# A change to a kernel

A Trainium2 kernel in Tile for eight cores. Each change is traced through the code before it is run; then its result is given, and at the end why.

## The inputs

From the reference program:

~~~python
D_MODEL = 1024
BATCH = 1
SEQ = 512
DEPTH = 1
ATTN_HEADS = 8
HEAD_DIM = 64
ATTN_WIDTH = ATTN_HEADS * HEAD_DIM
IDX_HEADS = 8
IDX_DIM = 64
TOPK_MAX = 256
Q_BLOCK = 128
POOL_WINDOWS = (2, 4, 8, 16)
POOL_GROUPS = len(POOL_WINDOWS)
POOL_WIDTH = D_MODEL - ATTN_WIDTH
POOL_GROUP_DIM = POOL_WIDTH // POOL_GROUPS
REL_BUCKETS = 32
REL_MAX_DIST = 128
N_GROUPS = 4
EXPERTS_PER_GROUP = 8
N_EXPERTS = N_GROUPS * EXPERTS_PER_GROUP
TOP_K_INNER = 2
D_EXPERT = 256
LN_EPS = 1e-5
DEEPNORM_ALPHA = (2 * DEPTH) ** 0.25
DEEPNORM_BETA = (8 * DEPTH) ** -0.25
Q_OFF = 0
K_OFF = Q_OFF + ATTN_WIDTH
V_OFF = K_OFF + ATTN_WIDTH
IQ_OFF = V_OFF + ATTN_WIDTH
IK_OFF = IQ_OFF + IDX_HEADS * IDX_DIM
IW_OFF = IK_OFF + IDX_DIM
P_OFF = IW_OFF + IDX_HEADS
IN_WIDTH = P_OFF + POOL_WIDTH
kernel_name = 'hybrid_dsa_pool_hmoe_deepnorm'
_drawn_inputs = setup_float32
def setup_float32(seed: int = 0) -> dict:
    key = jax.random.key(0)
    ks = jax.random.split(key, 17)
    nrm = lambda k, shape, s: jax.random.normal(k, shape, jnp.float32) * s
    col_scale = jnp.ones((IN_WIDTH,), jnp.float32).at[V_OFF:IQ_OFF].set(DEEPNORM_BETA)
    return {
        'x': nrm(ks[0], (BATCH, SEQ, D_MODEL), 1.0),
        'w_in': nrm(ks[1], (DEPTH, D_MODEL, IN_WIDTH), D_MODEL ** -0.5) * col_scale,
        'w_pool': nrm(ks[2], (DEPTH, POOL_GROUPS, POOL_GROUP_DIM, POOL_GROUP_DIM), POOL_GROUP_DIM ** -0.5),
        'pool_scale': 1.0 + nrm(ks[3], (DEPTH, POOL_WIDTH), 0.05),
        'w_out': nrm(ks[4], (DEPTH, D_MODEL, D_MODEL), D_MODEL ** -0.5) * DEEPNORM_BETA,
        'rel_bias': nrm(ks[5], (REL_BUCKETS, ATTN_HEADS), 0.5),
        'ln1_g': 1.0 + nrm(ks[6], (DEPTH, D_MODEL), 0.05),
        'ln1_b': nrm(ks[7], (DEPTH, D_MODEL), 0.02),
        'w_r1': nrm(ks[8], (DEPTH, D_MODEL, N_GROUPS), D_MODEL ** -0.5),
        'b_r1': nrm(ks[9], (DEPTH, N_GROUPS), 0.01),
        'w_r2': nrm(ks[10], (DEPTH, D_MODEL, N_EXPERTS), D_MODEL ** -0.5),
        'b_r2': nrm(ks[11], (DEPTH, N_EXPERTS), 0.01),
        'w_gate': nrm(ks[12], (DEPTH, N_EXPERTS, D_MODEL, D_EXPERT), D_MODEL ** -0.5),
        'w_up': nrm(ks[13], (DEPTH, N_EXPERTS, D_MODEL, D_EXPERT), D_MODEL ** -0.5),
        'w_down': nrm(ks[14], (DEPTH, N_EXPERTS, D_EXPERT, D_MODEL), D_EXPERT ** -0.5) * DEEPNORM_BETA,
        'ln2_g': 1.0 + nrm(ks[15], (DEPTH, D_MODEL), 0.05),
        'ln2_b': nrm(ks[16], (DEPTH, D_MODEL), 0.02),
    }
def setup_float32(seed=0):
    import zlib
    import numpy as np
    out = dict(_drawn_inputs(seed))
    spreads = {}
    factors = {'pool_scale': 3.225, 'rel_bias': 2.778, 'b_r1': 29.891, 'b_r2': 8.0, 'ln2_b': 2.861}
    for name, (base, spread) in spreads.items():
        noise = np.random.default_rng([zlib.crc32(name.encode()), seed]).standard_normal(out[name].shape)
        drawn = base * np.exp(spread * noise) if base else spread * noise
        out[name] = __import__('jax').numpy.asarray(drawn.astype(out[name].dtype))
    for name, factor in factors.items():
        out[name] = (out[name] * factor).astype(out[name].dtype)
    return out
def setup_inputs():
    return {k: jnp.asarray(v).astype(jnp.bfloat16) for k, v in setup_float32(0).items()}
~~~

## The kernel

This version passes the check below.

~~~python
import math
from statistics import NormalDist
import ml_dtypes
import numpy as np
import concourse.bass as bass
from concourse import mybir
F = mybir.ActivationFunctionType
A = mybir.AluOpType
X = mybir.AxisListType.X
BF = mybir.dt.bfloat16
F32 = mybir.dt.float32
U32 = mybir.dt.uint32
I32 = mybir.dt.int32
ENG = mybir.EngineType
NEG = -1.0e30
LOW = -(2.0 ** 127)
ALPHA = 2.0 ** 0.25
EPS = 1e-5
GROUP = [list(range(8))]
CAP = 64
NIT = 4
def input_shard_spec():
    c = ("core_a", "core_b", "hbm")
    return {
        "x": (None, c, None),
        "w_gate": (None, c, None, None),
        "w_up": (None, c, None, None),
        "w_down": (None, c, None, None),
    }
def _rel_bucket(n):
    n = np.maximum(n, 0)
    nf = np.maximum(n, 1).astype(np.float32)
    large = 16 + (np.log(nf / np.float32(16)) / np.float32(math.log(8.0)) * np.float32(16)).astype(np.int32)
    large = np.minimum(large, 31)
    return np.where(n < 16, n, large)
def _consts():
    bf = ml_dtypes.bfloat16
    ident = np.eye(128, dtype=np.float32)
    jrev = np.zeros((128, 128), np.float32)
    dup = np.zeros((128, 128), np.float32)
    for a in range(2):
        for i in range(64):
            jrev[a * 64 + 63 - i, a * 64 + i] = 1.0
            dup[a * 64 + i, i] = dup[a * 64 + i, 64 + i] = 1.0
    strict = np.triu(np.ones((128, 128), np.float32), 1)
    iota = np.tile(np.arange(64, dtype=np.float32), (128, 1))
    strict -= 4096.0 * ident
    quad = np.tile(np.eye(32, dtype=np.float32), (4, 4)) / 1024.0
    cbf = np.concatenate([jrev, strict, quad], axis=1).astype(bf)
    thr = np.tile(np.arange(1, 9, dtype=np.float32) * CAP, (128, 1))
    cf = np.concatenate([iota - 4096.0, thr], axis=1)
    m = np.arange(1024)
    dist = 511 - m
    oh = np.zeros((33, 1024), np.float32)
    b = _rel_bucket(dist)
    for i in range(1024):
        oh[b[i] if dist[i] >= 0 else 32, i] = 1.0
    band = np.zeros((8, 128, 3, 128), np.float32)
    caus = np.zeros((8, 128, 512), np.float32)
    row = np.zeros((8, 128, 26), np.float32)
    nd = NormalDist()
    for r in range(8):
        w = (2, 4, 8, 16)[r // 2]
        for o in range(128):
            for kind in range(3):
                cnt = min(o + 1, w) if kind == 0 else w
                for s in range(o - cnt + 1, o + 1):
                    if kind < 2 and s >= 0:
                        band[r, s, kind, o] += 1.0 / cnt
                    if kind == 2 and s < 0:
                        band[r, 128 + s, kind, o] += 1.0 / cnt
                if kind < 2:
                    band[r, o, kind, o] -= 1.0
        for i in range(128):
            q = 64 * r + i % 64
            caus[r, i, q + 1:] = NEG
            n = q + 1
            row[r, i, 10:26] = np.arange(16)
            if n <= 128:
                row[r, i, 0:4] = (0.0, 0.0, -1.0e29, n)
            else:
                row[r, i, 0:4] = (1.0, nd.inv_cdf(1.0 - 124.0 / n), 0.0, 128.0)
                z = nd.inv_cdf(1.0 - 124.0 / n)
                row[r, i, 4:4 + NIT] = 0.8 * 0.75 ** np.arange(NIT) / (n * nd.pdf(z))
    return (np.concatenate([ident, dup], axis=1).astype(bf), cbf, cf.astype(np.float32), oh.astype(bf), band.reshape(8, 128, 384).astype(bf),
            caus.astype(bf), row)
def kernel(tc, ins, outs):
    nc = tc.nc
    PE, V, S, G = nc.tensor, nc.vector, nc.scalar, nc.gpsimd
    id_np, cbf_np, cf_np, oh_np, band_np, caus_np, row_np = _consts()
    id_d = nc.inline_tensor(id_np, name="id_const")
    cbf_d = nc.inline_tensor(cbf_np, name="cbf_const")
    cf_d = nc.inline_tensor(cf_np, name="cf_const")
    oh_d = nc.inline_tensor(oh_np, name="oh_const")
    band_d = nc.inline_tensor(band_np, name="band_const")
    caus_d = nc.inline_tensor(caus_np, name="caus_const")
    row_d = nc.inline_tensor(row_np, name="row_const")
    tab_d = nc.dram_tensor("tab_scratch", [8, 1024], BF)
    win = ins["w_in"][0].rearrange("(k p) n -> p k n", p=128)
    wout = ins["w_out"][0].rearrange("(k p) n -> p k n", p=128)
    xs_in = ins["x"][0]
    out = outs[0][0]
    with tc.sbuf_pool(name="s", bufs=1) as sp, tc.psum_pool(name="p", bufs=1) as pp, tc.manual_schedule(
        engines={ENG.PE, ENG.Activation, ENG.DVE, ENG.SP}
    ):
        def sb(name, shape, dt=BF, tag=None):
            return sp.tile(shape, dt, name=name, tag=tag or name)
        def ps(shape, dt=F32, tag="b"):
            return pp.tile(shape, dt, name="bank", tag=tag, bufs={"b": 3, "L": 4, "w": 1}[tag])
        wz = sb("wz", [128, 512])
        V.memset(wz[:], 0.0)
        p_warm = ps([128, 512], tag="w")
        def warm(n, w=256):
            for _ in range(n * 512 // w):
                PE.matmul(p_warm[:, 0:w], lhsT=wz[:, 0:128], rhs=wz[:, 0:w], start=True, stop=True)
        warm(7, 128)
        xin = sb("xin", [64, 1024])
        idd = sb("idd", [128, 256])
        ident = idd[:, 0:128]
        dup = idd[:, 128:256]
        w_ik = sb("w_ik", [128, 8, 72])
        w_iq = sb("w_iq", [128, 8, 512])
        cbf = sb("cbf", [128, 384])
        cf = sb("cf", [128, 72], F32)
        ohc = sb("ohc", [33, 1024])
        rbx = sb("rbx", [33, 8])
        wk = sb("wk", [128, 8, 128])
        wq = sb("wq", [128, 8, 64])
        wvu = sb("wvu", [128, 8, 2, 64])
        caus = sb("caus", [128, 512])
        row = sb("row", [128, 26], F32)
        band = sb("band", [128, 3, 128])
        bias = sb("bias", [128, 4, 512])
        w_o = sb("w_o", [128, 8, 1024])
        xr = sb("xr", [128, 512])
        wpl = sb("wpl", [64, 8, 128])
        pscale = sb("pscale", [128, 4])
        wr = sb("wr", [128, 2, 4, 40])
        wr1 = sb("wr1", [128, 2, 4, 4])
        wr2 = sb("wr2", [128, 2, 4, 32])
        br = sb("br", [1, 40])
        gb = sb("gb", [128, 2, 512])
        gq = sb("gq", [128, 2, 256])
        wgu = sb("wgu", [128, 4, 2, 8, 256])
        wd = sb("wd", [128, 4, 2, 1024])
        loads = []
        def load(o, i, depth=3):
            d = nc.sync.dma_start(out=o, in_=i, allow_slow_non_contiguous=True)
            if len(loads) >= depth:
                tc.add_manual_dep(
                    d.ins, loads[-depth].ins.name,
                    mybir.DependencyInfo(mybir.DependencyClass.Sync, mybir.DependencyReason.DATA),
                    reason="bounded queue depth",
                )
            loads.append(d)
            return d
        V.memset(rbx[:], NEG)
        nc.sync.dma_start(out=xin[:], in_=xs_in[:, :])
        S.dma_start(out=idd[:], in_=id_d[:, :])
        load(w_ik[:], win[:, :, 2048:2120])
        load(w_iq[:, :, 0:256], win[:, :, 1536:1792])
        load(w_iq[:, :, 256:512], win[:, :, 1792:2048])
        S.dma_start(out=ohc[:], in_=oh_d[:, :])
        S.dma_start(out=rbx[0:32, :], in_=ins["rel_bias"][:, :])
        S.preload_act_table(F.Exp)
        pid = nc.sync.partition_id()
        load(caus[:], caus_d[bass.ds(pid, 1), :, :].rearrange("o p f -> (o p) f"))
        load(row[:], row_d[bass.ds(pid, 1), :, :].rearrange("o p f -> (o p) f"))
        pr2 = (pid // 2) * 128
        load(wk[:], win[:, :, bass.ds(pr2 + 512, 128)])
        load(wq[:], win[:, :, bass.ds(pid * 64, 64)])
        load(wvu[:, :, 0, :], win[:, :, bass.ds(pid * 64 + 1024, 64)])
        load(wvu[:, :, 1, :], win[:, :, bass.ds(pid * 64 + 2120, 64)])
        jrev = cbf[:, 0:128]
        strict = cbf[:, 128:256]
        iota = cf[:, 0:64]
        thr = cf[:, 64:72]
        ones = sb("ones", [128, 128])
        onesf = sb("onesf", [1, 128], F32)
        pairm = sb("pairm", [128, 128], F32)
        quadm = sb("quadm", [128, 128], F32)
        G.memset(ones[:], 1.0)
        G.memset(onesf[:], 1.0)
        pidP = PE.partition_id()
        onec = sb("onec", [128, 1], F32)
        V.memset(onec[:], 1.0)
        halfc = sb("halfc", [128, 1], F32)
        V.memset(halfc[:], 0.5)
        nhalf = sb("nhalf", [128, 1], F32)
        V.memset(nhalf[:], -0.5)
        qblk = sb("qblk", [128, 4, 128])
        iqblk = sb("iqblk", [128, 4, 128])
        G.memset(iqblk[:], 0.0)
        G.memset(qblk[:], 0.0)
        epsr = sb("epsr", [1, 2], F32)
        V.memset(epsr[:], 0.0)
        V.memset(epsr[:, 1:2], EPS)
        top2 = sb("top2", [64, 8], F32)
        V.memset(top2[:], 3.0e38)
        V.memset(br[:], NEG)
        V.memset(wr[:], 0.0)
        xd = sb("xd", [128, 8, 2, 64])
        p_x = ps([128, 8, 64], BF)
        for k in range(8):
            PE.transpose(p_x[:, k, :], xin[:, k * 128:(k + 1) * 128], ident[0:64, 0:64])
        V.tensor_copy(xd[:, :, 0, :], p_x[:])
        S.activation(xd[:, :, 1, :], p_x[:], F.Copy)
        ikT = sb("ikT", [128, 64])
        xA = sb("xA", [128, 8, 512])
        ikA = sb("ikA", [128, 512])
        ks = sb("ks", [128, 256])
        kA = sb("kA", [128, 8, 256])
        qs = sb("qs", [64, 512])
        qA = sb("qA", [64, 8, 64])
        vs = sb("vs", [128, 4, 64])
        us = sb("us", [128, 4, 64])
        vA = sb("vA", [128, 8, 256])
        pls = sb("pls", [64, 512])
        plA = sb("plA", [64, 8, 64])
        with tc.collective(
            replica_groups=GROUP, shared_outs=[ikA[:], xA[:], kA[:], qA[:], vA[:], plA[:]], sems=6
        ) as cc:
            s_ik, s_x, s_k, s_q, s_v, s_pl = cc.sems
            p_ik = ps([128, 64])
            for a in range(2):
                for k in range(8):
                    PE.matmul(p_ik[a * 64:a * 64 + 64, :], lhsT=w_ik[:, k, 0:64], rhs=xd[:, k, 0, :], start=(k == 0), stop=(k == 7))
            V.tensor_copy(ikT[:], p_ik[:])
            i1 = cc.remote_dma_broadcast_einops(ikA[:].rearrange("p (r f) -> p r f", r=8), ikT[:], remote_sem=s_ik, repeat="R p f -> S p R f")
            i2 = cc.remote_dma_broadcast_einops(
                xA[:].rearrange("p k (r f) -> p k r f", r=8), xd[:, :, 0, :], remote_sem=s_x, repeat="R p k f -> S p k R f")
            def iq_half(h):
                p_iq = ps([128, 2, 64], tag="L")
                for j in (2 * h, 2 * h + 1):
                    for k in range(8):
                        PE.matmul(p_iq[:, j - 2 * h, :], lhsT=w_iq[:, k, j * 128:(j + 1) * 128], rhs=xd[:, k, 0, :], start=(k == 0), stop=(k == 7))
                jj = slice(2 * h, 2 * h + 2)
                S.activation(iqblk[0:64, jj, 0:64], p_iq[0:64], F.Copy)
                V.tensor_copy(iqblk[64:128, jj, 64:128], p_iq[64:128])
            iq_half(0)
            p_iw = ps([128, 8])
            for k in range(8):
                PE.matmul(p_iw[:], lhsT=xd[:, k, :, :].rearrange("p a f -> p (a f)"), rhs=w_ik[:, k, 64:72], start=(k == 0), stop=(k == 7))
            iw = sb("iw", [128, 4], F32)
            for a in range(2):
                pr = slice(a * 64, a * 64 + 64)
                V.tensor_copy(iw[pr, :], p_iw[pr, :].rearrange("p (j a) -> p a j", a=2)[:, a, :])
            wdiag = sb("wdiag", [128, 4, 128])
            V.tensor_tensor(wdiag[:], dup.unsqueeze(1).to_broadcast([128, 4, 128]), iw[:].unsqueeze(2).to_broadcast([128, 4, 128]), op=A.mult)
            warm(2)
            iq_half(1)
            cc.wait_inc(s_ik, i1, acquire=[ikA[:]])
            relu = sb("relu", [128, 4, 512])
            for j in range(4):
                p_d = ps([128, 512], tag="L")
                PE.matmul(p_d[:], lhsT=iqblk[:, j, :], rhs=ikA[:], start=True, stop=True)
                if j % 2:
                    V.tensor_scalar(relu[:, j, :], p_d[:], 0.0, None, op0=A.max)
                else:
                    S.activation(relu[:, j, :], p_d[:], F.Relu)
            tab = sb("tab", [8, 1024])
            for hf in range(2):
                p_t = ps([8, 512])
                PE.matmul(p_t[:], lhsT=rbx[:], rhs=ohc[:, hf * 512:(hf + 1) * 512], start=True, stop=True)
                S.activation(tab[:, hf * 512:(hf + 1) * 512], p_t[:], F.Copy)
            S.dma_start(out=tab_d[:, :], in_=tab[:])
            off = 448 - pid * 64
            def toep(head0, nh, step):
                base = tab_d[head0:head0 + 1, bass.ds(off, 512)]
                return bass.AP(tensor=base.tensor, offset=base.offset, ap=[[1, 64], [step * 1024, nh], [1, 512]])
            wo_k = [4, 5, 6, 7, 0, 1, 2, 3]
            def wo_load(n):
                for _ in range(n):
                    k = wo_k.pop(0)
                    load(w_o[:, k, :], wout[:, k, :])
            wo_load(1)
            for a in range(2):
                load(bias[a * 64:(a + 1) * 64, :, :], toep(a, 4, 2))
            nc.sync.dma_start(out=band[:].rearrange("p a b -> p (a b)"), in_=band_d[bass.ds(pid, 1), :, :].rearrange("o p f -> (o p) f"))
            nc.sync.dma_start(out=wpl[:], in_=ins["w_pool"][0].rearrange("g (a c) d -> c (g a) d", a=2))
            nc.sync.dma_start(out=pscale[:], in_=ins["pool_scale"][0].rearrange("(g d) -> d g", d=128), allow_slow_non_contiguous=True)
            nc.sync.dma_start(out=cbf[:], in_=cbf_d[:, :])
            p_s = ps([128, 512])
            for j in range(4):
                PE.matmul(p_s[:], lhsT=wdiag[:, j, :], rhs=relu[:, j, :], start=(j == 0), stop=False, skip_group_check=True)
            st6 = sb("st6", [128, 6], F32)
            mv = sb("mv", [128, 2], F32)
            sig = sb("sig", [128, 1], F32)
            t = sb("t", [128, 1], F32)
            dn = sb("dn", [128, NIT], F32)
            V.bn_stats(st6[:], p_s[:])
            V.bn_aggr(mv[:], st6[:])
            G.tensor_tensor(sig[:], mv[:, 1:2], halfc[:], op=A.pow)
            G.tensor_scalar(pairm[:], dup, 1.0 / 1024.0, None, op0=A.mult)
            V.scalar_tensor_tensor(t[:], mv[:, 0:1], row[:, 0:1], row[:, 2:3], op0=A.mult, op1=A.add)
            cc.wait_inc(s_x, i2, acquire=[xA[:]])
            tok4 = (pidP % 2) * 256
            PE.matmul(p_s[:], lhsT=ident, rhs=caus[:], start=False, stop=True, skip_group_check=True)
            xb = sb("xb", [128, 512])
            S.activation(xb[:], p_s[:], F.Copy)
            p_k = ps([128, 256], tag="L")
            for k in range(8):
                PE.matmul(p_k[:], lhsT=wk[:, k, :], rhs=xA[:, k, bass.ds(tok4, 256)], start=(k == 0), stop=(k == 7))
            S.activation(ks[:], p_k[:], F.Copy)
            i3 = cc.remote_dma_broadcast_einops(kA[:], ks[:], remote_sem=s_k, repeat="R p f -> S p R f")
            p_q = ps([64, 512], tag="L")
            for k in range(8):
                PE.matmul(p_q[:], lhsT=wq[:, k, :], rhs=xA[:, k, :], start=(k == 0), stop=(k == 7))
            S.activation(qs[:], p_q[:], F.Copy, scale=0.125)
            i3q = cc.remote_dma_broadcast_einops(qA[:], qs[:], remote_sem=s_q, rearrange="R p (S f) -> S p R f")
            p_vu = ps([128, 4, 128])
            for tt in range(4):
                for k in range(8):
                    PE.matmul(p_vu[:, tt, :], lhsT=xA[:, k, tt * 128:(tt + 1) * 128], rhs=wvu[:, k, :, :].rearrange("p a f -> p (a f)"), start=(k == 0), stop=(k == 7))
            vs_done = S.activation(vs[:], p_vu[:, :, 0:64], F.Copy)
            S.activation(us[:], p_vu[:, :, 64:128], F.Copy)
            warm(3)
            i4 = cc.remote_dma_broadcast_einops(vA[:], vs[:].rearrange("p t f -> p (t f)"), remote_sem=s_v, repeat="R p f -> S p R f")
            def gated(d, gate):
                tc.add_manual_dep(
                    d.ins, gate.ins.name,
                    mybir.DependencyInfo(mybir.DependencyClass.Sync, mybir.DependencyReason.DATA),
                    reason="exchange first",
                )
            def gated_wo(n, gate):
                n0 = len(loads)
                wo_load(n)
                gated(loads[n0], gate)
            junk = sb("junk", [128, 512])
            cnt = sb("cnt", [128, NIT + 1], F32)
            tm = sb("tm", [128, 1], F32)
            V.scalar_tensor_tensor(t[:], sig[:], row[:, 1:2], t[:], op0=A.mult, op1=A.add)
            V.tensor_scalar(dn[:], row[:, 4:4 + NIT], sig[:], None, op0=A.mult)
            for n in range(NIT):
                c = cnt[:, n:n + 1]
                V.tensor_scalar(junk[:], xb[:], t[:], 0.0, op0=A.is_ge, op1=A.add, accum_out=c)
                V.scalar_tensor_tensor(tm[:], dn[:, n:n + 1], -121.0, t[:], op0=A.mult, op1=A.add)
                V.scalar_tensor_tensor(t[:], c, dn[:, n:n + 1], tm[:], op0=A.mult, op1=A.add)
            ind = sb("ind", [128, 512], F32)
            m = sb("m", [128, 1], F32)
            c = cnt[:, NIT:NIT + 1]
            y = sb("y", [128, 512], F32)
            pen = sb("pen", [128, 16], F32)
            v8 = sb("v8", [128, 16], F32)
            v8b = sb("v8b", [128, 16], F32)
            mb = sb("mb", [128, 512])
            bad = sb("bad", [128, 2], F32)
            V.tensor_scalar(ind[:], p_s[:], t[:], 0.0, op0=A.is_ge, op1=A.add, accum_out=c)
            V.scalar_tensor_tensor(y[:], ind[:], LOW, p_s[:], op0=A.mult, op1=A.add)
            V.tensor_tensor(m[:], row[:, 3:4], c, op=A.subtract)
            V.max(v8[:, 0:8], y[:])
            V.tensor_scalar(pen[:], row[:, 10:26], m[:], LOW, op0=A.is_ge, op1=A.mult)
            V.tensor_scalar(bad[:, 0:1], m[:], 16.5, None, op0=A.is_gt)
            V.scalar_tensor_tensor(v8b[:, 0:8], v8[:, 0:8], LOW / 2, pen[:, 0:8], op0=A.max, op1=A.add)
            V.scalar_tensor_tensor(bad[:, 1:2], m[:], -0.5, bad[:, 0:1], op0=A.is_lt, op1=A.add)
            p_fl = ps([1, 1])
            PE.matmul(p_fl[:], lhsT=bad[:, 1:2], rhs=onec[:], start=True, stop=True)
            fl = sb("fl", [1, 1], I32)
            S.activation(fl[:], p_fl[:], F.Copy)
            V.match_replace(ind[:], v8b[:, 0:8], y[:], LOW)
            V.max(v8[:, 8:16], ind[:])
            V.scalar_tensor_tensor(v8b[:, 8:16], v8[:, 8:16], LOW / 2, pen[:, 8:16], op0=A.max, op1=A.add)
            V.match_replace(y[:], v8b[:, 8:16], ind[:], LOW)
            fv = nc.values_load(fl[0:1, 0:1], engines=(ENG.DVE,), min_val=0, max_val=128)
            V.tensor_scalar(mb[:], y[:], -1.0e38, NEG, op0=A.is_gt, op1=A.mult)
            p_pl = ps([64, 4, 128])
            for o in range(4):
                PE.matmul(p_pl[:, o, :], lhsT=us[:, o, :], rhs=band[:, 0 if o == 0 else 1, :], start=True, stop=(o == 0))
                if o:
                    PE.matmul(p_pl[:, o, :], lhsT=us[:, o - 1, :], rhs=band[:, 2, :], start=False, stop=True)
            pls_done = S.activation(pls[:], p_pl[:].rearrange("p a b -> p (a b)"), F.Copy)
            i5 = cc.remote_dma_broadcast_einops(plA[:], pls[:], remote_sem=s_pl, rearrange="R p (S f) -> S p R f")
            def small(o, i):
                nc.sync.dma_start(out=o, in_=i, allow_slow_non_contiguous=True)
            def spread(j, n):
                base = ins[n][0:1, :]
                if j < 2:
                    small(gb[:, j, :], bass.AP(tensor=base.tensor, offset=base.offset, ap=[[512, 2], [0, 64], [1, 512]]))
                else:
                    small(gq[:, j - 2, :], bass.AP(tensor=base.tensor, offset=base.offset, ap=[[256, 4], [0, 32], [1, 256]]))
            wo_load(2)
            gated_wo(1, pls_done)
            small(cf[:], cf_d[:, :])
            small(br[:, 0:4], ins["b_r1"][:, :])
            small(br[:, 8:40], ins["b_r2"][:, :])
            wo_load(1)
            small(xr[0:64, :], xs_in[:, 0:512])
            wo_load(1)
            small(xr[64:128, :], xs_in[:, 512:1024])
            wo_load(1)
            spread(0, "ln1_g")
            wo_load(1)
            spread(1, "ln1_b")
            moe_loads = []
            for e in range(4):
                for m, n in ((0, "w_gate"), (1, "w_up")):
                    src = ins[n][0][e].rearrange("(k p) n -> p k n", p=128)
                    for h in range(2):
                        moe_loads.append((wgu[:, e, m, 4 * h:4 * h + 4], src[:, 4 * h:4 * h + 4]))
            for h in range(2):
                for e in range(4):
                    src = ins["w_down"][0][e].rearrange("(k p) n -> p k n", p=128)
                    moe_loads.append((wd[:, e, :, h * 512:(h + 1) * 512], src[:, :, h * 512:(h + 1) * 512]))
            def moe_load(n, gate=None):
                for _ in range(n):
                    d = load(*moe_loads.pop(0), depth=4)
                    if gate is not None:
                        gated(d, gate)
            moe_load(1)
            small(wr1[:], ins["w_r1"][0].rearrange("(h p k) n -> p h k n", h=2, k=4))
            moe_load(1)
            small(wr2[:], ins["w_r2"][0].rearrange("(h p k) n -> p h k n", h=2, k=4))
            moe_load(1)
            spread(2, "ln2_g")
            moe_load(1)
            spread(3, "ln2_b")
            moe_load(4)
            p_l = [ps([128, 512], tag="L") for _ in range(4)]
            for j in range(4):
                PE.matmul(p_l[j][:], lhsT=jrev, rhs=bias[:, j, :], start=True, stop=False, skip_group_check=True)
            cc.wait_inc(s_k, i3, acquire=[kA[:]])
            cc.wait_inc(s_q, i3q, acquire=[qA[:]])
            for a in range(2):
                pr = slice(a * 64, a * 64 + 64)
                S.activation(qblk[pr, :, a * 64:a * 64 + 64], qA[:].rearrange("p (j a) f -> p a j f", a=2)[:, a], F.Copy)
            for j in range(4):
                PE.matmul(p_l[j][:], lhsT=qblk[:, j, :], rhs=kA[:, 2 * j:2 * j + 2, :].rearrange("p t f -> p (t f)"), start=False, stop=True, skip_group_check=True)
            cc.wait_inc(s_v, i4, acquire=[vA[:]])
            cc.wait_inc(s_pl, i5, acquire=[plA[:]])
        catT = sb("catT", [128, 8, 64])
        with tc.If(fv > 0):
            m8 = sb("m8", [128, 8], F32)
            V.tensor_copy(y[:], p_s[:])
            with tc.tile_critical(name="topk"):
                with V.Fori(0, 16):
                    V.max(m8[:], y[:])
                    V.match_replace(y[:], m8[:], y[:], LOW)
            V.tensor_scalar(mb[:], y[:], -1.0e38, NEG, op0=A.is_gt, op1=A.mult)
        lg = sb("lg", [128, 4, 512], F32)
        P = sb("P", [128, 4, 512])
        nmax = sb("nmax", [128, 4], F32)
        den = sb("den", [128, 4], F32)
        rden = sb("rden", [128, 4], F32)
        dg = sb("dg", [128, 4, 128])
        PT = sb("PT", [128, 4, 4, 128])
        def soft1(j):
            V.tensor_tensor_reduce(lg[:, j, :], p_l[j][:], mb[:], -1.0, 3.0e38, A.add, A.min, nmax[:, j:j + 1])
            S.activation(P[:, j, :], lg[:, j, :], F.Exp, scale=-1.0, bias=nmax[:, j:j + 1], accum_out=den[:, j:j + 1])
        def soft2(*js):
            for j in js:
                V.reciprocal(rden[:, j:j + 1], den[:, j:j + 1])
            for j in js:
                V.tensor_scalar(dg[:, j, :], ident, rden[:, j:j + 1], None, op0=A.mult)
        def trans(j):
            p_t = ps([128, 4, 128], tag="L")
            for tt in range(4):
                PE.matmul(p_t[:, tt, :], lhsT=P[:, j, tt * 128:(tt + 1) * 128], rhs=dg[:, j, :], start=True, stop=True)
            return p_t
        def evac(j, p_t, dve):
            if dve:
                V.tensor_copy(PT[:, j], p_t[:])
            else:
                S.activation(PT[:, j], p_t[:], F.Copy)
        def pv(j):
            p_av = ps([128, 64])
            for a in range(2):
                h = 2 * j + a
                for tt in range(4):
                    PE.matmul(p_av[a * 64:a * 64 + 64, :], lhsT=vA[:, h, tt * 64:(tt + 1) * 64], rhs=PT[:, j, tt, a * 64:a * 64 + 64], start=(tt == 0), stop=(tt == 3), skip_group_check=True)
            return p_av
        def cat(j, p_av):
            V.tensor_copy(catT[:, j, :], p_av[:])
        def oproj(j):
            for hf in range(2):
                PE.matmul(p_o[hf * 64:hf * 64 + 64, :], lhsT=catT[:, j, :], rhs=w_o[:, j, hf * 512:(hf + 1) * 512], start=False, stop=(j == 3), skip_group_check=True)
        for j in range(3):
            soft1(j)
        warm(2)
        p_m = ps([128, 4, 64])
        for g in range(4):
            for a in range(2):
                PE.matmul(p_m[:, g, :], lhsT=wpl[:, 2 * g + a, :], rhs=plA[:, 2 * g + a, :], start=(a == 0), stop=(a == 1))
        V.tensor_tensor(catT[:, 4:8, :], p_m[:], pscale[:].unsqueeze(2).to_broadcast([128, 4, 64]), op=A.mult)
        soft2(0)
        soft1(3)
        p_o = ps([128, 512])
        def pool_o(k, first=False):
            for hf in range(2):
                PE.matmul(p_o[hf * 64:hf * 64 + 64, :], lhsT=catT[:, k, :], rhs=w_o[:, k, hf * 512:(hf + 1) * 512], start=first, stop=False, skip_group_check=True)
        pool_o(4, True)
        t0 = trans(0)
        soft2(1)
        pool_o(5)
        t1 = trans(1)
        evac(0, t0, True)
        evac(1, t1, False)
        pool_o(6)
        a0 = pv(0)
        soft2(2, 3)
        t2 = trans(2)
        t3 = trans(3)
        evac(2, t2, False)
        evac(3, t3, True)
        S.preload_act_table(F.Sqrt)
        pool_o(7)
        a1 = pv(1)
        cat(0, a0)
        oproj(0)
        cat(1, a1)
        a2 = pv(2)
        oproj(1)
        cat(2, a2)
        a3 = pv(3)
        oproj(2)
        cat(3, a3)
        oproj(3)
        G.tensor_copy(wr[:, :, :, 0:4], wr1[:])
        G.tensor_copy(wr[:, :, :, 8:40], wr2[:])
        def ln_a(res, parts, w, mat, nm, wn=0):
            yy = sb("yy" + nm, [128, w], F32)
            sq = sb("sq" + nm, [128, w])
            n = len(parts)
            st = sb("st" + nm, [128, 2 * n], F32)
            p_st = ps([128, 2])
            warm(wn)
            PE.matmul(p_st[:], lhsT=onesf[:], rhs=epsr[:], start=True, stop=False)
            for h, p_y in enumerate(parts):
                hs = slice(h * w // n, (h + 1) * w // n)
                V.scalar_tensor_tensor(yy[:, hs], res[:, hs], ALPHA, p_y, op0=A.mult, op1=A.add, accum_out=st[:, 2 * h:2 * h + 1])
                if h == 1:
                    V.scalar_tensor_tensor(sq[:, hs], yy[:, hs], 1.0, yy[:, hs], op0=A.mult, op1=A.mult, accum_out=st[:, 2 * h + 1:2 * h + 2])
                else:
                    S.activation(sq[:, hs], yy[:, hs], F.Square, accum_out=st[:, 2 * h + 1:2 * h + 2])
                PE.matmul(p_st[:], lhsT=mat, rhs=st[:, 2 * h:2 * h + 2], start=False, stop=(h == n - 1))
            return yy, p_st
        def ln_b(yy, p_st, w, g, nm):
            mv = sb("lmv" + nm, [128, 2], F32)
            ssq = sb("ssq" + nm, [128, 1], F32)
            sd = sb("sd" + nm, [128, 1], F32)
            u1 = sb("u1" + nm, [128, w], F32)
            V.tensor_copy(mv[:], p_st[:])
            S.activation(ssq[:], p_st[:, 0:1], F.Square)
            S.activation(sd[:], ssq[:], F.Sqrt, scale=-1.0, bias=mv[:, 1:2])
            V.scalar_tensor_tensor(u1[:], yy[:], mv[:, 0:1], g, op0=A.subtract, op1=A.mult)
            return sd, u1
        def ln_c(sd, u1, b, o):
            V.reciprocal(sd[:], sd[:])
            return V.scalar_tensor_tensor(o, u1[:], sd[:], b, op0=A.mult, op1=A.add)
        hb = sb("hb", [128, 512])
        yy, p_st = ln_a(xr[:], [p_o[:, 0:256], p_o[:, 256:512]], 512, pairm[:], "1", 2)
        warm(7)
        rs, u1 = ln_b(yy, p_st, 512, gb[:, 0, :], "1")
        S.preload_act_table(F.Exp)
        hb_done = ln_c(rs, u1, gb[:, 1, :], hb[:])
        hA = sb("hA", [128, 4, 1024])
        cA = sb("cA", [128, 4, 4])
        recv = sb("recv", [128, 2, 8, 256], tag="xA")
        oA = sb("oA", [128, 2, 8, 256], tag="w_iq")
        yp = sb("yp", [128, 4, 1024], tag="w_o")
        with tc.collective(replica_groups=GROUP, shared_outs=[hA[:], cA[:], recv[:], oA[:]], sems=7) as cc:
            s_h0, s_h1, s_c, s_y0, s_y1, s_o0, s_o1 = cc.sems
            s_y, s_o = (s_y0, s_y1), (s_o0, s_o1)
            j0 = cc.remote_dma_broadcast_einops(hA[:, :, 0:512], hb[0:64, :], remote_sem=s_h0, repeat="R (t i) f -> S (R i) t f", sizes=dict(t=4, i=16))
            j1 = cc.remote_dma_broadcast_einops(hA[:, :, 512:1024], hb[64:128, :], remote_sem=s_h1, repeat="R (t i) f -> S (R i) t f", sizes=dict(t=4, i=16))
            hT = sb("hT", [128, 2, 4, 64])
            p_h = ps([128, 4, 128], BF)
            for k in range(4):
                PE.transpose(p_h[:, k, :], hb[:].rearrange("p (j k) -> p k j", k=4)[:, k, :], ident)
            V.tensor_copy(hT[:].rearrange("p h c t -> p c h t"), p_h[:].rearrange("p c (h t) -> p c h t", h=2))
            p_r = ps([64, 40])
            PE.matmul(p_r[:], lhsT=ones[0:1, 0:64], rhs=br[:], start=True, stop=False)
            for k in range(8):
                PE.matmul(p_r[:], lhsT=hT[:, k // 4, k % 4, :], rhs=wr[:, k // 4, k % 4, :], start=False, stop=(k == 7))
            warm(14)
            gm = sb("gm", [64, 8], F32)
            gi = sb("gi", [64, 8], U32)
            V.max_with_indices(gm[:], gi[:], p_r[:, 0:8])
            gif = sb("gif", [64, 1], F32)
            V.tensor_copy(gif[:], gi[:, 0:1])
            gpen = sb("gpen", [64, 4], F32)
            V.tensor_scalar(gpen[:], row[0:64, 10:14], gif[:], NEG, op0=A.not_equal, op1=A.mult)
            lsel = sb("lsel", [64, 32], F32)
            V.tensor_tensor(lsel[:].rearrange("p (g e) -> p g e", g=4), p_r[:, 8:40].rearrange("p (g e) -> p g e", g=4), gpen[:].unsqueeze(2).to_broadcast([64, 4, 8]), op=A.add)
            em = sb("em", [64, 8], F32)
            V.max(em[:], lsel[:])
            nem = sb("nem", [64, 1], F32)
            V.tensor_scalar(nem[:], em[:, 0:1], -1.0, None, op0=A.mult)
            V.tensor_copy(top2[:, 0:2], em[:, 0:2])
            ngm = sb("ngm", [64, 1], F32)
            V.tensor_scalar(ngm[:], gm[:, 0:1], -1.0, None, op0=A.mult)
            E = sb("E", [64, 32], F32)
            S.activation(E[:], lsel[:], F.Exp, bias=nem[:])
            eg = sb("eg", [64, 4], F32)
            seg = sb("seg", [64, 1], F32)
            S.activation(eg[:], p_r[:, 0:4], F.Exp, bias=ngm[:], accum_out=seg[:])
            S.preload_act_table(F.Silu)
            mrk = sb("mrk", [64, 32], F32)
            V.match_replace(mrk[:], top2[:], lsel[:], LOW)
            cw = sb("cw", [64, 32], F32)
            sw = sb("sw", [64, 1], F32)
            V.scalar_tensor_tensor(cw[:], mrk[:], LOW / 2, E[:], op0=A.is_lt, op1=A.mult, accum_out=sw[:])
            V.tensor_tensor(sw[:], sw[:], seg[:], op=A.mult)
            rw = sb("rw", [64, 1], F32)
            V.reciprocal(rw[:], sw[:])
            cmb = sb("cmb", [64, 32])
            cmb_done = V.tensor_scalar(cmb[:], cw[:], rw[:], None, op0=A.mult)
            moe_load(len(moe_loads), cmb_done)
            j2 = cc.remote_dma_broadcast_einops(cA[:], cmb[:], remote_sem=s_c, rearrange="R (t i) (S e) -> S (R i) t e", sizes=dict(t=4, i=16, e=4))
            cc.wait_inc(s_h0, j0, acquire=[hA[:, :, 0:512]])
            cc.wait_inc(s_h1, j1, acquire=[hA[:, :, 512:1024]])
            cc.wait_inc(s_c, j2, acquire=[cA[:]])
            msk = sb("msk", [128, 4, 4])
            V.tensor_scalar(msk[:], cA[:], 0.0, None, op0=A.is_gt)
            p_c = ps([128, 5, 4])
            for tt in range(4):
                for tp in range(tt + 1):
                    PE.matmul(p_c[:, tt, :], lhsT=strict if tp == tt else ones, rhs=msk[:, tp, :], start=(tp == 0), stop=(tp == tt))
            for tp in range(4):
                PE.matmul(p_c[:, 4, :], lhsT=ones, rhs=msk[:, tp, :], start=(tp == 0), stop=(tp == 3))
            posf = sb("posf", [128, 4, 4], F32)
            mx = sb("mx", [1, 1], F32)
            nj = sb("nj", [1, 8], F32)
            nxf = sb("nxf", [1, 1], F32)
            nxi = sb("nxi", [1, 1], I32)
            D = sb("D", [128, 4, 4, CAP])
            xg = sb("xg", [128, 8, 4 * CAP])
            wsl = sb("wsl", [128, 2], F32)
            DT = sb("DT", [128, 2, 4, 128])
            ys = sb("ys", [128, 2, 1024])
            sg = [sb("sg%d" % e, [128, 2, CAP], F32) for e in range(4)]
            aT = [sb("aT%d" % e, [128, 2, CAP]) for e in range(4)]
            yx = sb("yx", [128, 4, 1024], tag="lg")
            for tt in range(4):
                V.tensor_tensor(D[:, tt], iota.unsqueeze(1).to_broadcast([128, 4, CAP]), p_c[:, tt, :].unsqueeze(2).to_broadcast([128, 4, CAP]), op=A.is_equal)
            V.tensor_reduce(mx[:], p_c[0:1, 4, :], axis=X, op=A.max)
            V.tensor_scalar(nj[:], thr[0:1, :], mx[:], 0.0, op0=A.is_lt, op1=A.add, accum_out=nxf[:])
            V.tensor_scalar(nxf[:], nxf[:], 4.0, None, op0=A.mult)
            V.tensor_copy(nxi[:], nxf[:])
            V.tensor_copy(posf[:], p_c[:, 0:4, :])
            def gather(kks, acts):
                p_gs = [ps([128, 2, 4 * CAP], tag="L") for _ in kks]
                for tt in range(4):
                    for kk, p_g in zip(kks, p_gs):
                        for b in range(2):
                            k = kk * 2 + b
                            PE.matmul(p_g[:, b, :], lhsT=hA[:, tt, k * 128:(k + 1) * 128], rhs=D[:, tt].rearrange("p e c -> p (e c)"), start=(tt == 0 and b == 0), stop=(tt == 3), skip_group_check=True)
                for kk, p_g, act in zip(kks, p_gs, acts):
                    if act:
                        S.activation(xg[:, kk * 2:kk * 2 + 2, :], p_g[:], F.Copy)
                    else:
                        V.tensor_copy(xg[:, kk * 2:kk * 2 + 2, :], p_g[:])
            gather((0, 1), (True, True))
            nx = nc.values_load(nxi[0:1, 0:1], engines=(ENG.PE, ENG.Activation, ENG.DVE, ENG.Pool, ENG.SP), min_val=0, max_val=32)
            D2 = sb("D2", [128, 4, CAP])
            Dw = sb("Dw", [128, 4, CAP])
            xr2 = sb("xr2", [CAP, 1024], tag="plA")
            xg2 = sb("xg2", [128, 8, CAP], tag="kA")
            DT2 = sb("DT2", [CAP, 4, 128], tag="P")
            ys2 = sb("ys2", [CAP, 1024], tag="relu")
            sg2 = sb("sg2", [CAP, 256], F32)
            ar2 = sb("ar2", [CAP, 256])
            aT2 = sb("aT2", [128, 2, CAP])
            with tc.If(nx > 0):
                V.memset(yx[:], 0.0)
                with tc.For_i(0, nx) as i:
                    e = i % 4
                    pe = posf[:, :, bass.ds(e, 1)]
                    V.tensor_scalar(pe, pe, -float(CAP), None, op0=A.add)
                    V.tensor_tensor(D2[:], iota.unsqueeze(1).to_broadcast([128, 4, CAP]), pe.to_broadcast([128, 4, CAP]), op=A.is_equal)
                    V.tensor_tensor(Dw[:], D2[:], cA[:, :, bass.ds(e, 1)].to_broadcast([128, 4, CAP]), op=A.mult)
                    for hf in range(2):
                        p_g = ps([CAP, 512], tag="L")
                        for tt in range(4):
                            PE.matmul(p_g[:], lhsT=D2[:, tt, :], rhs=hA[:, tt, hf * 512:(hf + 1) * 512], start=(tt == 0), stop=(tt == 3))
                        V.tensor_copy(xr2[:, hf * 512:(hf + 1) * 512], p_g[:])
                    p_t = ps([128, 8, CAP], BF)
                    for k in range(8):
                        PE.transpose(p_t[:, k, :], xr2[:, k * 128:(k + 1) * 128], ident[0:CAP, 0:CAP])
                    V.tensor_copy(xg2[:], p_t[:])
                    p_f = ps([CAP, 2, 256], tag="L")
                    for mm in range(2):
                        for k in range(8):
                            PE.matmul(p_f[:, mm, :], lhsT=xg2[:, k, :], rhs=wgu[:, bass.ds(e, 1), mm, k, :].rearrange("p o f -> p (o f)"), start=(k == 0), stop=(k == 7))
                    S.activation(sg2[:], p_f[:, 0, :], F.Silu)
                    V.tensor_tensor(ar2[:], sg2[:], p_f[:, 1, :], op=A.mult)
                    p_t = ps([128, 2, CAP], BF)
                    for f in range(2):
                        PE.transpose(p_t[:, f, :], ar2[:, f * 128:(f + 1) * 128], ident[0:CAP, 0:CAP])
                    V.tensor_copy(aT2[:], p_t[:])
                    p_t = ps([CAP, 4, 128], BF)
                    for tt in range(4):
                        PE.transpose(p_t[:, tt, :], Dw[:, tt, :], ident)
                    V.tensor_copy(DT2[:], p_t[:])
                    for hf in range(2):
                        hs = slice(hf * 512, (hf + 1) * 512)
                        p_y = ps([CAP, 512])
                        for f in range(2):
                            PE.matmul(p_y[:], lhsT=aT2[:, f, :], rhs=wd[:, bass.ds(e, 1), f, hs].rearrange("p o f -> p (o f)"), start=(f == 0), stop=(f == 1))
                        V.tensor_copy(ys2[:, hs], p_y[:])
                        for tt in range(4):
                            p_y = ps([128, 512], tag="L")
                            PE.matmul(p_y[:], lhsT=DT2[:, tt, :], rhs=ys2[:, hs], start=True, stop=True)
                            V.tensor_tensor(yx[:, tt, hs], p_y[:], yx[:, tt, hs], op=A.add)
            def gate_up(e):
                p_f = ps([128, 2, 2, CAP], tag="L")
                for mm in range(2):
                    for f in range(2):
                        for k in range(8):
                            PE.matmul(p_f[:, mm, f, :], lhsT=wgu[:, e, mm, k, f * 128:(f + 1) * 128], rhs=xg[:, k, e * CAP:(e + 1) * CAP], start=(k == 0), stop=(k == 7))
                S.activation(sg[e][:], p_f[:, 0], F.Silu)
                V.tensor_tensor(aT[e][:], sg[e][:], p_f[:, 1], op=A.mult)
            def down():
                for hf in range(2):
                    for pr in range(2):
                        p_y = ps([128, 512])
                        for a in range(2):
                            e = pr * 2 + a
                            for f in range(2):
                                PE.matmul(p_y[a * 64:a * 64 + 64, :], lhsT=aT[e][:, f, :], rhs=wd[:, e, f, hf * 512:(hf + 1) * 512], start=(f == 0), stop=(f == 1), skip_group_check=True)
                        if pr:
                            V.tensor_scalar(ys[:, pr, hf * 512:(hf + 1) * 512], p_y[:], wsl[:, pr:pr + 1], None, op0=A.mult)
                        else:
                            S.activation(ys[:, pr, hf * 512:(hf + 1) * 512], p_y[:], F.Copy, scale=wsl[:, pr:pr + 1])
            def combine(tts):
                for hf in range(2):
                    for tt in tts:
                        p_y = ps([128, 512], tag="L")
                        for pr in range(2):
                            PE.matmul(p_y[:], lhsT=DT[:, pr, tt, :], rhs=ys[:, pr, hf * 512:(hf + 1) * 512], start=(pr == 0), stop=(pr == 1))
                        o = yp[:, tt, hf * 512:(hf + 1) * 512]
                        if tt % 2:
                            V.tensor_copy(o, p_y[:])
                        else:
                            S.activation(o, p_y[:], F.Copy)
            gather((2, 3), (False, True))
            p_w = ps([128, 2, 4])
            for pr in range(2):
                for tt in range(4):
                    PE.matmul(p_w[:, pr, :], lhsT=D[:, tt, 2 * pr:2 * pr + 2, :].rearrange("p e c -> p (e c)"), rhs=cA[:, tt, :], start=(tt == 0), stop=(tt == 3))
            for pr in range(2):
                for a in range(2):
                    S.activation(wsl[a * 64:a * 64 + 64, pr:pr + 1], p_w[a * 64:a * 64 + 64, pr, 2 * pr + a:2 * pr + a + 1], F.Copy)
            for pr in range(2):
                p_t = ps([128, 4, 128], BF)
                for tt in range(4):
                    PE.transpose(p_t[:, tt, :], D[:, tt, 2 * pr:2 * pr + 2, :].rearrange("p e c -> p (e c)"), ident)
                V.tensor_copy(DT[:, pr], p_t[:])
            for e in range(4):
                gate_up(e)
            down()
            incs = [[], []]
            for half in range(2):
                tp = slice(2 * half, 2 * half + 2)
                combine((2 * half, 2 * half + 1))
                with tc.If(nx > 0):
                    V.tensor_tensor(yp[:, tp], yp[:, tp], yx[:, tp], op=A.add)
                for cq in range(4):
                    incs[half].append(cc.remote_dma_broadcast_einops(
                        recv[cq * 32:cq * 32 + 32, half], yp[:, tp, cq * 256:cq * 256 + 256], remote_sem=s_y[half],
                        rearrange="R (S i) t f -> S (t i) R f", sizes=dict(t=2, i=16)))
                cc.wait_inc(s_y[half], sum(incs[half]), acquire=[recv[:, half]])
            ob = sb("ob", [128, 2, 256])
            hbq = sb("hbq", [128, 2, 256])
            S.preload_act_table(F.Sqrt)
            S.activation(quadm[:], cbf[:, 256:384], F.Copy)
            for half in range(2):
                p_q = ps([128, 256])
                for cq in range(4):
                    h0 = (cq // 2) * 64 + half * 32
                    PE.matmul(p_q[cq * 32:cq * 32 + 32, :], lhsT=ident[:, h0:h0 + 32], rhs=hb[:, (cq % 2) * 256:(cq % 2) * 256 + 256], start=True, stop=True, skip_group_check=True, tile_position=(0, cq * 32))
                S.activation(hbq[:, half], p_q[:], F.Copy)
            warm(3)
            lna = []
            lnb = []
            for half in range(2):
                p_z = ps([128, 256])
                for r in range(8):
                    PE.matmul(p_z[:], lhsT=ident, rhs=recv[:, half, r, :], start=(r == 0), stop=(r == 7))
                lna.append(ln_a(hbq[:, half], [p_z[:]], 256, quadm[:], "2%d" % half))
                if half == 0:
                    lnb.append(ln_b(*lna[0], 256, gq[:, 0, :], "20"))
            def send_o(half):
                ln_c(*lnb[half], gq[:, 1, :], ob[:, half])
                jo = cc.remote_dma_broadcast_einops(oA[:, half], ob[:, half], remote_sem=s_o[half], repeat="R p f -> S p R f")
                cc.wait_inc(s_o[half], jo, acquire=[oA[:, half]])
            send_o(0)
            lnb.append(ln_b(*lna[1], 256, gq[:, 0, :], "21"))
            send_o(1)
        ov = out.rearrange("(r h t) (c f) -> h c t r f", r=8, h=2, c=4)
        for half in range(2):
            for cq in range(4):
                (nc.sync if cq % 2 else S).dma_start(out=ov[half, cq], in_=oA[cq * 32:cq * 32 + 32, half])
~~~

## The check

Each version is built for the chip and then run in the instruction-level simulator with its race detector on. The run must end, and the outputs must be finite and agree with the reference within bounds. A version can fail by a data race, a semaphore race, a deadlock, NaN or inf, wrong values, a read of memory that it has not written, or a refusal by the build. The simulator fills memory that was never written with NaN and refuses most reads of bytes that still belong to an earlier tile. Tile gives a tile its slot at its first write; tiles of one tag take their slots in the order in which the code first writes them, while other ready work may be reordered; a deadlock over slots is found when the kernel is built.

## Change 1, to the kernel above

~~~diff
--- before.py
+++ after.py
@@ -4,6 +4,7 @@
 import numpy as np
 import concourse.bass as bass
 from concourse import mybir
+from concourse.libnrt import PhysicalAddress, get_dma_mask_from_physical, logical_to_physical_core_id
 F = mybir.ActivationFunctionType
 A = mybir.AluOpType
 X = mybir.AxisListType.X
@@ -779,13 +780,20 @@
                 lna.append(ln_a(hbq[:, half], [p_z[:]], 256, quadm[:], "2%d" % half))
                 if half == 0:
                     lnb.append(ln_b(*lna[0], 256, gq[:, 0, :], "20"))
-            def send_o(half):
-                ln_c(*lnb[half], gq[:, 1, :], ob[:, half])
-                jo = cc.remote_dma_broadcast_einops(oA[:, half], ob[:, half], remote_sem=s_o[half], repeat="R p f -> S p R f")
-                cc.wait_inc(s_o[half], jo, acquire=[oA[:, half]])
-            send_o(0)
+            ln_c(*lnb[0], gq[:, 1, :], ob[:, 0])
             lnb.append(ln_b(*lna[1], 256, gq[:, 0, :], "21"))
-            send_o(1)
+            ln_c(*lnb[1], gq[:, 1, :], ob[:, 1])
+            for arm in tc.SwitchCoreId([ENG.Pool], n=128):
+                me = arm.logical
+                first = me - me % 8
+                phys = [logical_to_physical_core_id(first + r, arm.node_id_4, trn_type="TRN2") for r in range(8)]
+                masks = [get_dma_mask_from_physical(q, phys[0]) for q in phys]
+                to = PhysicalAddress.from_phys(phys[0], node_id=arm.node_id_4)
+                for half in range(2):
+                    cc.remote_dma(oA[:, half, me % 8], ob[:, half], remote_sem=s_o[half], pid=to.pnc, routing_id=to.rid, dma_engine_mask=masks[me % 8])
+                if me % 8 == 0:
+                    for half in range(2):
+                        cc.wait_inc(s_o[half], sum(bin(q).count("1") for q in masks), acquire=[oA[:, half]])
         ov = out.rearrange("(r h t) (c f) -> h c t r f", r=8, h=2, c=4)
         for half in range(2):
             for cq in range(4):
~~~

### Trace

1. The diff, hunk by hunk.
 - Import hunk: adds `PhysicalAddress`, `get_dma_mask_from_physical` and `logical_to_physical_core_id`. No memory is touched.
 - Tail hunk: `send_o` is removed, with two `remote_dma_broadcast_einops` into `oA` and two `cc.wait_inc(s_o[half], jo, acquire=[oA[:, half]])`.
 - `ln_c` for half 0, `ln_b` for half 1 and `ln_c` for half 1 now run in a row, writing `ob[:, 0]` and `ob[:, 1]`.
 - A switch over 128 core ids on Pool is added. Each arm issues two `cc.remote_dma` into `oA[:, half, me % 8]`; arms with `me % 8 == 0` also wait on `s_o[half]`.
 - Unchanged after it: eight DMAs from `oA` to `out`.

2. The LayerNorm order. Before, half 0 ran `ln_c`, then its send, then `ln_b(*lna[1], ...)`. Now the sends follow both `ln_c` calls. Does `lnb[1]` exist when read? `lnb` holds one entry after the loop (`if half == 0`), and the append comes before `ln_c(*lnb[1], ...)`. `ln_c` writes `sd` in place and then `ob[:, half]`; tile names "20" and "21" keep the halves apart. No PSUM tile is added: both `p_z` and both `p_st` are taken as before, and `p_st` for half 1 is still read by `ln_b` later. Closed.

3. Shapes of the new send. `oA` is [128, 2, 8, 256], so `oA[:, half, me % 8]` is [128, 256]. `ob[:, half]` is [128, 256]. For me = 0 the destination is block 0, for me = 5 block 5, for me = 7 block 7. The old `repeat="R p f -> S p R f"` gave sender R block R of the same view. The layout agrees with the later reader `ov[half, cq]`, whose r axis is that block index. Both operands are bf16 in SBUF, legal for a DMA.

4. Addressing. For me = 13, `first` is 8, `phys` lists logical 8 to 15, and `phys[0]` is the core for logical 8. `to` is made from `phys[0]` in every arm. So every core of the group of eight sends to one core only, the group's first; `to` takes no other value. In the old lines the source was repeated to every R/S pair, so all eight cores received all eight blocks.

5. The semaphore count on the first core. Could its wait be short or never met? Sender r uses `masks[r]`, and the wait asks for the sum of the popcounts of all eight masks. If each engine in a mask posts one increment, the waited total is exactly the arriving total, for each half on its own semaphore `s_o0` or `s_o1`. The two halves do not share a semaphore, so neither can fill the other's count. The Trainium skill's DMA page warns that only the full count means all data landed; the sum is the full count. How many increments `remote_dma` posts per engine is not printed, so no fault is drawn from it.

6. Does anything order a sender's write into the first core's `oA` with that core's older use of the slot? `oA` shares tag "w_iq" with `w_iq`, whose last readers are the `iq_half` matmuls in the first collective. Before sending, each core has passed `cc.wait_inc(s_y[half], ...)`, which needs the first core's own `recv` blocks, computed long after those matmuls, and `oA` is listed in `shared_outs` at the collective's entry. That suspicion closes.

7. Source reuse. `ob` is written once per half, before the sends, and no later line writes it. The Pool sends depend on the VectorE `ln_c` results through Tile's tracking of `ob`. Closed.

8. Now the removed waits. The old `wait_inc` with `acquire=[oA[:, half]]` ran on every core. Now `if me % 8 == 0:` guards it, so cores 1 to 7 acquire nothing. Who writes `oA` on core 3? Step 4 shows that every remote DMA goes to core 0. Local writers of `oA`: none; its only mentions are the `sb` line, `shared_outs`, the send, the wait and the final reads. So on cores 1 to 7 no byte of `oA` is ever written under that name.

9. The final loop is not guarded. `(nc.sync if cq % 2 else S).dma_start(out=ov[half, cq], in_=oA[cq * 32:cq * 32 + 32, half])` runs on all eight cores. First trip on core 3: half 0, cq 0 reads `oA[0:32, 0]`, 8 x 256 bf16 per partition. Middle trip: half 1, cq 0, issued from ACT, reads `oA[0:32, 1]`. Last trip: half 1, cq 3 reads `oA[96:128, 1]` from SP. All 128 partitions x 2 x 8 x 256 elements are read, none of them received. `oA` takes 2 x 8 x 256 x 2 = 8192 bytes per partition, and `w_iq` 8 x 512 x 2 = 8192 bytes, so the slot is precisely the one that held the index-query weights.

10. What do those reads meet? The bytes are either still those of the earlier `w_iq` tile, which the simulator refuses, or a never-written `oA`. Could a line after the switch copy the result from core 0 to the others? The printed code ends with the output loop, so none does. Only if cores 1 to 7 were excused from the check altogether would this be harmless; no printed line says so.

11. Weighing. On core 0 the counts, layout and ordering hold. On cores 1 to 7 the unguarded output DMAs read an `oA` that no one wrote, on every schedule. The forecast is a refused read of memory still belonging to an earlier tile or never written. The remaining doubt is whether the check looks at the first core alone.

Verdict before the run: it reads memory that it has not written, or goes out of bounds (chance of passing: 23 in 100).

### Result

The version read memory that it had not written, or went out of bounds.

~~~text
concourse.bass_interp.WorkerFailure: Worker process crashed during simulation: 2 (exit code 1), 3 (exit code 1), 4 (exit code 1), 5 (exit code 1), 6 (exit code 1), 7 (exit code 1), 8 (exit code 1)
Worker 2 raised RuntimeError: Attempt to read data for sbuf tensor oA_704 (id: 100) accessed memory that's potentially conflicting with
- w_iq_136 (line 108, id: 10)
(The other workers' errors are in this exception's `raised`, and on stderr.)
~~~

## Trying a fix

Steps 8 and 9 found it: workers 2 to 8 are the seven cores that never receive, and each unguarded output DMA there reads `oA_704` over `w_iq_136`. The repair confines those reads to the receiving core, whose SP value `pid` is 0.

~~~diff
--- before.py
+++ after.py
@@ -796,5 +796,6 @@
                         cc.wait_inc(s_o[half], sum(bin(q).count("1") for q in masks), acquire=[oA[:, half]])
         ov = out.rearrange("(r h t) (c f) -> h c t r f", r=8, h=2, c=4)
-        for half in range(2):
-            for cq in range(4):
-                (nc.sync if cq % 2 else S).dma_start(out=ov[half, cq], in_=oA[cq * 32:cq * 32 + 32, half])
+        with tc.If(pid < 1):
+            for half in range(2):
+                for cq in range(4):
+                    nc.sync.dma_start(out=ov[half, cq], in_=oA[cq * 32:cq * 32 + 32, half])
~~~

Only the first core now reads `oA`, after the join has carried its two acquired counts, so the seven refused reads disappear. All eight output DMAs move to SP because `pid` is held there alone. The main risk is that the check compares every core's `out`, which seven cores leave unwritten. A second risk is a wrong mask count on the first core, which the crashes may have hidden. These leave the outcome open. Chance of passing: 52 in 100.

The patched version passed the check.

The run confirms that no refused read remains and that the first core's announced counts are met in the simulator; the patched version was not run on a chip. The patch cures the fault and keeps the gather to one core. It gives up the split of output DMAs over SP and ACT, and seven cores now leave `out` unwritten. "All eight output DMAs move to SP" is false: the four odd `cq` DMAs were already there.

## Why change 1 failed

The check's statement gives the rule that decides the case: the simulator refuses most reads of bytes that still belong to an earlier tile. Before the change, `repeat="R p f -> S p R f"` pushed every sender's block to every receiver, so all eight cores had a written `oA` to store. The refusal is the simulator's: by the code, a chip would store stale weights into the other seven cores' `out`, while the first core's is unaffected.

The trace in hindsight. Steps 4, 8 and 9 decided it. Step 10 allowed that the unguarded reads would do no harm if cores 1 to 7 were excused from the check altogether; they were not, since their reads were refused. The patched version passes with their `out` unwritten, so their output values are likely not compared. Step 11's doubt about the first core alone concerned values and did not protect the read.

Step 6's words that a core "has passed `cc.wait_inc(s_y[half], ...)`" are loose: that call holds no engine. The order comes from the core's reads of `recv`, which wait for the count and on which `ob`, and so the send, depend. No run isolates that ordering, though the passing run raised no race there. Step 8's missing waits are not themselves the cause: the join pads the other arms up to the largest total, and no data arrives on those cores either way. Step 5 left open the increments per mask bit; the pass shows that the announced sum was met in the simulator.

To carry over. When an all-to-all send becomes a send to one core, check every core's remaining reads of the destination buffer: if the buffer has no local writer, a reader left outside the arms meets the slot's earlier tile, or bytes never written, on the cores that no longer receive.
